# A change to a kernel

A Trainium2 kernel in Tile. Each change is traced through the code before it is run; then its result is given, and at the end why.

## The inputs

From the reference program:

~~~python
D_MODEL = 1024
BATCH = 1
SEQ = 512
DEPTH = 2
HEAD_DIM = 64
NSA_Q_HEADS = 6
NSA_KV_HEADS = 2
NSA_HPG = NSA_Q_HEADS // NSA_KV_HEADS
NSA_WIDTH = NSA_Q_HEADS * HEAD_DIM
N_BRANCH = 3
NSA_KV_COLS = N_BRANCH * 2 * NSA_KV_HEADS * HEAD_DIM
CMP_BLOCK = 32
CMP_STRIDE = 16
CMP_HIDDEN = 64
SEL_BLOCK = 64
SEL_TOP_N = 16
WINDOW = 512
FORCE_SCORE = 1.0e4
GLA_HEADS = 6
GLA_DK = 32
GLA_DV = 64
GLA_WIDTH = GLA_HEADS * GLA_DV
GLA_GATE_RANK = 16
GLA_GATE_NORM = 16.0
GLA_CHUNK = 64
POOL_WINDOWS = (2, 4, 8, 16)
POOL_GROUPS = 4
POOL_GROUP = 64
POOL_WIDTH = POOL_GROUPS * POOL_GROUP
MIX_WIDTH = NSA_WIDTH + GLA_WIDTH + POOL_WIDTH
SPLIT_SIZES = (NSA_WIDTH, NSA_KV_COLS, NSA_Q_HEADS * N_BRANCH,
               GLA_HEADS * GLA_DK, GLA_HEADS * GLA_DK, GLA_WIDTH, GLA_GATE_RANK, GLA_WIDTH,
               POOL_WIDTH)
P_IN = sum(SPLIT_SIZES)
D_FF = 4 * D_MODEL
ROPE_THETA = 500000.0
ROPE_DIM = HEAD_DIM // 4
Q_BLOCK = 128
SEL_Q_BLOCK = 32
LN_EPS = 1e-5
NA_QC = 16
def setup_inputs(seed=0):
    out = dict(first_inputs(seed))
    for name, value in second_inputs(seed + 1).items():
        if name != "x":
            out[name + "_2"] = value
    return out
def setup_inputs(seed=0):
    import zlib
    import numpy as np
    out = dict(_drawn_inputs(seed))
    spreads = {}
    factors = {'cmp_pos': 8.815,
     'gla_w_gate2': 2.931,
     'gla_b_gate': 8.0,
     'gla_norm_g': 22.282,
     'pool_scale': 25.904,
     'b_sink_2': 8.0}
    for name, (base, spread) in spreads.items():
        noise = np.random.default_rng([zlib.crc32(name.encode()), seed]).standard_normal(out[name].shape)
        drawn = base * np.exp(spread * noise) if base else spread * noise
        out[name] = __import__('jax').numpy.asarray(drawn.astype(out[name].dtype))
    for name, factor in factors.items():
        out[name] = (out[name] * factor).astype(out[name].dtype)
    return out
~~~

## The kernel

This version passes the check below. Parts that the changes do not touch are left out, as marked.

~~~python
from contextlib import ExitStack
import numpy as np
import concourse.bacc as _bacc
import concourse.bass as bass
import concourse.tile as _tile
from concourse import mybir
from concourse._compat import with_exitstack
from concourse.bass_utils import run_bass_kernel_spmd
F32 = mybir.dt.float32
F32R = mybir.dt.float32r
BF16 = mybir.dt.bfloat16
I32 = mybir.dt.int32
AF = mybir.ActivationFunctionType
OP = mybir.AluOpType
AX = mybir.AxisListType
PSUM = bass.MemoryType.PSUM
S, D = 512, 1024
NT = S // 128
KT = D // 128
ALPHA = 4 ** 0.25
NEG = -1e30
FF1, FF2 = 4096, 2816
P_IN = 2594
GLA0 = 1170
POOL_W = (2, 4, 8, 16)
RAW, WHL = 3, 4
XRAW, XWHL = 3, 2
RS1 = 1 + 3.2e-7
HP = 300
HPA = 100
OMM, SMM = 0, 0
HT, HF, HN = 1, 1, 5
AF_ = (0, 1, 4, 5)
AR = (0, 1, 2, 3)
HPB = 300
POPS = (1, 1, 2, 2)
POPB = 2
# ... lines 38 to 41 left out
    def rope(tok):
        ang = (tok.astype(f)[:, :, None] * inv).astype(f).astype(np.float64)
        c, s = np.cos(ang).astype(f), np.sin(ang).astype(f)
        return np.concatenate([c, c], -1), np.concatenate([-s, s], -1)
# ... lines 46 to 80 left out
def dap(x, off, dims):
    return bass.AP(tensor=x.tensor, offset=x.offset + off, ap=[list(d) for d in dims])
@with_exitstack
def tile_kernel(ctx: ExitStack, tc, a, out, stop=None):
    nc = tc.nc
    pe, act, dve, pool_e, sp = nc.tensor, nc.scalar, nc.vector, nc.gpsimd, nc.sync
    def mk(es, name, bufs, space=None):
        kw = {"space": space} if space else {}
        return es.enter_context(tc.tile_pool(name=name, bufs=bufs, **kw))
# ... lines 90 to 93 left out
    def open_extra():
        es = ExitStack()
        extra.extend((mk(es, "xraw", XRAW), mk(es, "xwhl", XWHL)))
        es.callback(extra.clear)
        return es
# ... lines 99 to 107 left out
    cst = cp.tile([128, 384], F32, name="cst")
    sp.dma_start(cst, a["c_cst"])
    ident = cst[:, 0:128]
# ... lines 111 to 115 left out
    def axt(name="ax", pool=None):
        if pool is None:
            turn[0] += 1
            pool = (ax, sx)[turn[0] % 2]
        return pool.tile([128, 512], F32, tag="ax", name=name)
    def mmt(name="mm"):
        return mm.tile([128, 512], F32, tag="mm", name=name)
    def split(h, l, src):
        act.copy(h, src)
        dve.tensor_tensor(l, src, h, OP.subtract)
    def unit(srcs, shape, gk=None):
# ... lines 127 to 132 left out
        raw = rp.tile([128, 1024], F32, tag="raw", name="raw")
# ... lines 134 to 140 left out
        wh = wp.tile([128, 1024], F32R, tag="wh", name="wh")[:, :2 * n]
        wl = wp.tile([128, 1024], F32R, tag="wl", name="wl")[:, :2 * n]
# ... lines 143 to 154 left out
        return (wh.rearrange("p (a b) -> p a b", a=2), wl.rearrange("p (a b) -> p a b", a=2))
    def mm3(ps, sh, sl, mh, ml, start, stop):
        pe.matmul(ps, sh, mh, start=start, stop=False)
        pe.matmul(ps, sl, mh, start=False, stop=False)
        pe.matmul(ps, sh, ml, start=False, stop=stop)
    def rsqrt(src, n, mul, eps):
        x = s_p.tile([128, n], F32, tag="rsx", name="rsx")
        dve.tensor_scalar(x, src, mul, eps, op0=OP.mult, op1=OP.add)
        return rsqrt_of(x, n)
    def rsqrt_of(x, n, post=1.0):
        y, b, xa, xb = (s_p.tile([128, n], F32, tag="rs" + i, name="rs" + i) for i in "ybpq")
# ... lines 166 to 177 left out
    def bcast_row(row_ap, n, tag="g"):
        t = g_p.tile([128, n], F32, tag=tag, name=tag)
        sp.dma_start(t, dap(row_ap, 0, [[0, 128], [1, n]]))
        return t
    gT = cp.tile([128, KT, 24], F32, name="gT")
    def load_gains():
        grow = t_p.tile([24, D], F32, tag="t4", name="grow")
        sp.dma_start(grow[0:16, :], a["norm_g_2"].rearrange("l n d -> (l n) d"))
        for i, nm in enumerate(("ln1_g", "ln1_b", "ln2_g", "ln2_b")):
            sp.dma_start(grow[16 + 2 * i:18 + 2 * i, :], a[nm])
        def turned():
            gps = axt()
            for k in range(KT):
                pe.transpose(gps[:, k * 24:(k + 1) * 24], grow[:, k * 128:(k + 1) * 128], ident[:24, :24])
            dve.tensor_copy(gT.rearrange("p k n -> p (k n)"), gps[:, :KT * 24])
        later.append(turned)
    def load_mask(dst, c0):
        for c in range(0, dst.shape[1], 512):
            n = min(512, dst.shape[1] - c)
            v = t_p.tile([128, 512], F32, tag="gv", name="mskf")[:, :n]
            sp.dma_start(v, a["c_msk"][:, c0 + c:c0 + c + n])
            dve.tensor_copy(dst[:, c:c + n], v)
    def xT_tiles(p):
        return (p.tile([128, KT, S], F32R, tag="xh", name="xh"),
                p.tile([128, KT, S], F32R, tag="xl", name="xl"))
    def part_T(src, t, xT, k0, n):
        ps = axt().rearrange("p (j c) -> p j c", j=4)[:, :n]
        for j in range(n):
            pe.transpose(ps[:, j, :], src[:, j * 128:(j + 1) * 128], ident)
        split(xT[0][:, k0:k0 + n, t * 128:(t + 1) * 128], xT[1][:, k0:k0 + n, t * 128:(t + 1) * 128], ps)
    def to_T(src, t, xT, gi=None, bi=None):
        for q in range(2):
# ... lines 210 to 214 left out
            if gi is not None:
                v = t_p.tile([128, 4, 128], F32, tag="gv", name="gv")
# ... lines 217 to 223 left out
    def nat_tok(x, k, t):
        return x[:, k, t * 128:(t + 1) * 128]
    def perm_tok(x, k, t):
        return x[:, k, t:S:4]
    def gemm_T(xT, wsrc, shape, cons, sel=nat_tok, nk=KT, gi=None, pre=None):
        n = int(np.prod(shape[1:]))
        pss = [mm.tile([128, 512], F32, tag="mm", name="mm") for _ in range(NT)]
# ... lines 231 to 241 left out
    def gemm_steps(xT, wsrc, shape, cons, gi=None):
        n = int(np.prod(shape[1:]))
        us, pss = {}, {}
        def step(hf, ku):
# ... lines 246 to 251 left out
            for t in (2 * hf, 2 * hf + 1):
# ... lines 253 to 256 left out
                if ku == KT // 2 - 1:
                    cons(t, pss[t][:, :n])
        return [lambda hf=hf, ku=ku: step(hf, ku) for hf in range(2) for ku in range(KT // 2)]
    def cols(w, c0, n, ld):
        return lambda ku: dap(w, ku * 256 * ld + c0, [[ld, 128], [128 * ld, 2], [1, n]])
    def down_group(*args, **kw):
        for step in down_steps(*args, **kw):
            step()
    def down_steps(hid, w, row0, first, last, init, done, gi=None, us=None):
        us = {} if us is None else us
        def get(cc, u):
            r = row0 + u * 256
            if (cc, r) not in us:
                us[cc, r] = unit(dap(w, r * D + cc * 512, [[D, 128], [128 * D, 2], [1, 512]]), (2, 512),
                                 None if gi is None else (gi, r // 128))
            return us[cc, r]
        order = [(t, cc) for t in range(NT) for cc in range(2)] if last else \
                [(t, cc) for cc in range(2) for t in range(NT)]
        def step(t, cc):
            ps = mm.tile([128, 512], F32, tag="mm", name="mm")
            for f, (hh, hl) in enumerate(hid):
                wh, wl = get(cc, f // 2)
                mm3(ps, hh[:, t * 128:(t + 1) * 128], hl[:, t * 128:(t + 1) * 128],
                    wh[:, f % 2], wl[:, f % 2], f == 0, f == len(hid) - 1)
            sl = slice(cc * 512, cc * 512 + 512)
            if first:
                init(t, cc, sl, ps)
            else:
                dve.tensor_tensor(acc[t][:, sl], acc[t][:, sl], ps, OP.add)
            if last and cc == 1:
                done(t)
        return [lambda t=t, cc=cc: step(t, cc) for t, cc in order]
    def tiles(C, k0, k1):
        return [(C[0][:, k, :], C[1][:, k, :]) for k in range(k0, k1)]
    acc = [None] * NT
    h = [None] * NT
    def new_acc(t):
        acc[t] = a_p.tile([128, D], F32, tag="acc", name="acc")
    def init_res(t, cc, sl, ps):
        if cc == 0:
            new_acc(t)
        dve.scalar_tensor_tensor(acc[t][:, sl], h[t][:, sl], ALPHA, ps, op0=OP.mult, op1=OP.add)
    def init_copy(t, cc, sl, ps):
        if cc == 0:
            new_acc(t)
        act.copy(acc[t][:, sl], ps)
    def layer_norm(t, xT, gi, bi, g_b, b_b):
        st = s_p.tile([128, 12], F32, tag="bn", name="bn")
        mv = s_p.tile([128, 2], F32, tag="mv", name="mv")
        for q in range(2):
            dve.bn_stats(st[:, q * 6:q * 6 + 6], acc[t][:, q * 512:(q + 1) * 512])
        dve.bn_aggr(mv, st)
        if xT is None:
            dve.scalar_tensor_tensor(h[t], acc[t], mv[:, 0:1], g_b, op0=OP.subtract, op1=OP.mult)
            r = rsqrt(mv[:, 1:2], 1, 1.0, 1e-5)
            dve.scalar_tensor_tensor(h[t], h[t], r, b_b, op0=OP.mult, op1=OP.add)
            return
        r = rsqrt(mv[:, 1:2], 1, 1.0, 1e-5)
        dve.tensor_scalar(h[t], acc[t], mv[:, 0:1], r, op0=OP.subtract, op1=OP.mult)
        to_T(h[t], t, xT, gi, bi)
        def rest():
            dve.tensor_tensor(h[t], h[t], g_b, OP.mult)
            dve.tensor_tensor(h[t], h[t], b_b, OP.add)
        later.append(rest)
    later = []
    def run_later():
        for f in later:
            f()
        later.clear()
    def rms(src, post=1.0):
        ss = s_p.tile([128, 2], F32, tag="ss", name="ss")
        for q in range(2):
            scr = t_p.tile([128, 512], BF16, tag="gv", name="scr")
            act.activation(scr, src[:, q * 512:(q + 1) * 512], AF.Square, scale=D ** -0.5, accum_out=ss[:, q:q + 1])
        x = s_p.tile([128, 1], F32, tag="rsx", name="rsx")
        dve.scalar_tensor_tensor(x, ss[:, 0:1], 1e-6, ss[:, 1:2], op0=OP.add, op1=OP.add)
        return rsqrt_of(x, 1, post)
    def rms_T(t, xT):
        r = rms(h[t])
        xn = acc[t]
        for q in range(2):
            mark["act"] = act.activation(xn[:, q * 512:(q + 1) * 512], h[t][:, q * 512:(q + 1) * 512], AF.Copy,
                                         scale=r)
        if t == HT:
            hold[:] = [()] * HF + [(mark["dve"].ins, mark["act"].ins)] * HN
        to_T(xn, t, xT)
    def rms_add(t, y, g_b, post):
        yg = t_p.tile([128, D], F32, tag="t4", name="yg")
        r = rms(y, post)
        for q in range(2):
            sl = slice(q * 512, q * 512 + 512)
            dve.tensor_tensor(yg[:, sl], y[:, sl], g_b[:, sl], OP.mult)
        for q in range(2):
            sl = slice(q * 512, q * 512 + 512)
            dve.scalar_tensor_tensor(h[t][:, sl], yg[:, sl], r, h[t][:, sl], op0=OP.mult, op1=OP.add)
    def finish():
        for t in range(NT):
            sp.dma_start(out[t * 128:(t + 1) * 128, :], h[t])
    def hid_slot(C, s, f):
        return C[0][:, s * 4 + f, :], C[1][:, s * 4 + f, :]
    def ffn1(l, xT, C, tmp_p, done):
        w = a["w_up"][l]
        def up(g, halves):
            pss = [mm.tile([128, 512], F32, tag="mm", name="mm") for _ in range(4)]
            us = [None] * 4
            for hf in range(halves):
                n = S // halves
                ts = slice(hf * n, hf * n + n)
                for ku in range(4):
                    if hf == 0:
# ... lines 367 to 369 left out
                    for f in range(4):
                        fs_ = slice(f * 128, f * 128 + 128)
                        for j in range(2):
                            k = ku * 2 + j
# ... lines 374 to 379 left out
            for f in range(4):
                rl = tmp_p.tile([128, S], F32, tag="rl", name="rl")
# ... lines 382 to 384 left out
                split(hh, hl, rl)
                hid.append((hh, hl))
            return hid
        def dn(g, hid):
            down_group(hid, a["w_down"][l], g * 512, g == 0, g == G - 1, init_res, done)
        G = FF1 // 512
        prev = None
        for g in range(G):
            cur = up(g, 2 if g == 0 else 1)
            run_later()
            if prev is not None:
                dn(g - 1, prev)
            prev = cur
        dn(G - 1, prev)
    def ffn2(l, e, xT, C, tmp_p, done, gi):
        w = a["ffn_wi_2"][l, e]
        ld = 2 * FF2
        def up(c, halves, g, f0):
            pss = [mm.tile([128, 512], F32, tag="mm", name="mm") for _ in range(4)]
            us = [None] * 4
            for hf in range(halves):
                n = S // halves
                ts = slice(hf * n, hf * n + n)
                for ku in range(4):
                    if hf == 0:
                        us[ku] = unit([dap(w, (ku * 256 + i * 128) * ld + c * 256,
                                           [[ld, 128], [FF2, 2], [1, 256]]) for i in range(2)], (2, 2, 256), (gi, 2 * ku))
                    wh, wl = us[ku]
                    for i, c0 in enumerate((0, 256, 128, 384)):
                        fs_ = slice(c0, c0 + 128)
                        for j in range(2):
                            k = ku * 2 + j
# ... lines 417 to 422 left out
            for f in range(2):
                sg = tmp_p.tile([128, S], F32, tag="rl", name="rl")
# ... lines 425 to 427 left out
                split(hh, hl, sg)
                hid.append((hh, hl))
            return hid
        groups = [[0], [1, 2], [3, 4], [5, 6], [7, 8], [9, 10]]
        def dn(g, hid):
            down_group(hid, a["ffn_wo_2"][l, e], groups[g][0] * 256, g == 0, g == len(groups) - 1,
                       init_copy, done)
        prev = None
        for g, cs in enumerate(groups):
            cur = []
            for c in cs:
                cur += up(c, 2 if c == 0 else 1, g, len(cur))
            if prev is not None:
                dn(g - 1, prev)
            prev = cur
        dn(len(groups) - 1, prev)
    def rope(x, tab, t, nh, p):
        c, s = tab
        t1 = p.tile([128, 12, 16], F32, tag="rp1", name="rp1")[:, :nh]
        t2 = p.tile([128, 12, 16], F32, tag="rp2", name="rp2")[:, :nh]
        cb = c[:, t:t + 1, :].to_broadcast([128, nh, 16])
        sb = s[:, t:t + 1, :]
        dve.tensor_tensor(t1, x[:, :, 0:16], cb, OP.mult)
        dve.tensor_tensor(t2[:, :, 0:8], x[:, :, 8:16], sb[:, :, 0:8].to_broadcast([128, nh, 8]), OP.mult)
        dve.tensor_tensor(t2[:, :, 8:16], x[:, :, 0:8], sb[:, :, 8:16].to_broadcast([128, nh, 8]), OP.mult)
        dve.tensor_tensor(x[:, :, 0:16], t1, t2, OP.add)
    def headT(src):
        ps = axt()
        for t in range(NT):
            pe.transpose(ps[:64, t * 128:(t + 1) * 128], src(t), ident)
        return ps[:64]
    def stack_q(p, src, q=None, **kw):
        ps = headT(src)
        if q is None:
            q = p.tile([128, S], F32R, **kw)
        act.copy(q[0:64], ps)
        dve.tensor_tensor(q[64:128], ps, q[0:64], OP.subtract)
        return q
    def stack_k(p, src, nm, **kw):
        ps = headT(src)
        kh = p.tile([128, S], F32R, name=nm + "h", **{k: v + "h" for k, v in kw.items()})
        kl = p.tile([128, S], F32R, name=nm + "l", **{k: v + "l" for k, v in kw.items()})
        for x in (0, 64):
            act.copy(kh[x:x + 64], ps)
            dve.tensor_tensor(kl[x:x + 64], ps, kh[0:64], OP.subtract)
        return kh, kl
    def scores(ps, q, k, qs, ks):
        pe.matmul(ps, q[:, qs], k[0][:, ks], start=True, stop=False)
        pe.matmul(ps, q[:, qs], k[1][:, ks], start=False, stop=True)
    def softmax_pt(s_list, m, p_p, sc=0.125, tpool=None, width=512):
        nm = s_p.tile([128, 1], F32, tag="nm", name="nm")
        dve.tensor_scalar(nm, m, -sc, None, op0=OP.mult)
        blocks = []
        for i, s in enumerate(s_list):
            n = s.shape[-1]
            pr = p_p.tile([128, width], F32, tag="P", name="P")[:, :n]
            act.activation(pr, s, AF.Exp, bias=nm, scale=sc)
            tp = axt("tp", tpool)
            for b in range(n // 128):
                pe.transpose(tp[:, b * 128:(b + 1) * 128], pr[:, b * 128:(b + 1) * 128], ident)
            pt = p_p.tile([128, width], F32, tag="PT", name="PT")[:, :n]
            (act.copy if i % 2 == 0 else dve.tensor_copy)(pt, tp[:, :n])
            blocks += [pt[:, b * 128:(b + 1) * 128] for b in range(n // 128)]
        return blocks, nm
    def mixer1(l, xT, done, pre):
        ms = ExitStack()
# ... lines 494 to 501 left out
        nq = mp.tile([128, NT, 6, 64], F32, name="nq")
        nk0 = mp.tile([128, NT, 384], F32, name="nk0")
        nkw = mp.tile([128, NT, 128], F32, name="nkw")
        gat = mp.tile([128, NT, 18], F32, name="gat")
        v65 = mp.tile([128, NT, 2, 2, 65], F32, name="v65")
        msk = mp.tile([128, 512], BF16, name="msk")
        G = gp.tile([128, NT, 1424], F32, name="G")
        def up(c0, n, pre=None):
            gemm_T(xT, cols(w, GLA0 + c0, n, P_IN), (2, n), lambda t, ps: act.copy(G[:, t, c0:c0 + n], ps), pre=pre)
            run_later()
        up(0, 512, pre)
# ... lines 513 to 515 left out
        cg = gp.tile([128, 452], F32, name="cg")
        sp.dma_start(cg, a["c_gla"][:, 0:452])
        pb = []
        for e in range(2):
            x = t_p.tile([128, D], F32, tag="t4", name="pb")[:, :576]
            sp.dma_start(x, a["c_gla"][:, 580 + 576 * e:1156 + 576 * e])
            pb.append(x.rearrange("p (g c) -> p g c", g=4))
        cmpm = mp.tile([128, NT, 32], F32, name="cmpm")
        sp.dma_start(cmpm.rearrange("p t n -> p (t n)"), a["c_gla"][:, 452:580])
# ... lines 525 to 527 left out
        w2b = gp.tile([17, 192], F32, name="w2b")
        sp.dma_start(w2b[0:16, :], a["gla_w_gate2"][l])
        sp.dma_start(w2b[16:17, :], a["gla_b_gate"][l:l + 1])
        wpl = gp.tile([128, 2, 128], F32, name="wpl")
# ... lines 532 to 535 left out
        gb = g_p.tile([128, D], F32, tag="g", name="gb")
# ... lines 537 to 543 left out
        for gp2 in range(2):
# ... lines 545 to 552 left out
            pT = t_p.tile([128, 4, 128], F32, tag="gv", name="pT").rearrange("p a b -> p (a b)")
# ... lines 554 to 562 left out
        lrT = t_p.tile([128, D], F32, tag="t4", name="lrT")[:17, :S]
        pool_e.memset(lrT, 1.0)
        act.copy(lrT[0:16, :], tp[:16, :])
        gkk = gp.tile([128, NT, 192], F32, name="gkk")
        mn = gp.tile([128, NT, 192], F32, name="mn")
# ... lines 568 to 577 left out
        ke = gp.tile([128, NT, 192], F32, name="ke")
# ... lines 579 to 592 left out
        dec = gp.tile([96, NT, 2, 2], F32, name="dec")
# ... lines 594 to 600 left out
        qdT = gp.tile([96, 2, S], F32, name="qdT")
# ... lines 602 to 612 left out
        aTs = [gp.tile([128, 3, 128], F32, name=f"aT{i}") for i in range(3)]
# ... lines 614 to 616 left out
        osq = gp.tile([128, NT, 6], F32, name="osq")
        for t in range(NT):
# ... lines 619 to 636 left out
            for c in range(2):
# ... lines 638 to 649 left out
                dsm = t_p.tile([128, 2, 256], F32, tag="gv", name="dsm")[:96, :, :192]
# ... lines 651 to 653 left out
                else:
                    ns = gt.tile([96, 2, 192], F32, tag="st", name="st")
# ... lines 656 to 659 left out
            sq = t_p.tile([128, D], F32, tag="t4", name="osq2")[:, :384]
# ... lines 661 to 668 left out
        def c_q(t, ps):
            act.copy(nq[:, t].rearrange("p h d -> p (h d)"), ps)
            rope(nq[:, t], rope_nat, t, 6, mp)
        def c_k0(t, ps):
            act.copy(nk0[:, t], ps)
            rope(nk0[:, t, 0:128].rearrange("p (g d) -> p g d", g=2), rope_nat, t, 2, mp)
            rope(nk0[:, t, 256:384].rearrange("p (g d) -> p g d", g=2), rope_nat, t, 2, mp)
        def c_v(t, ps):
            act.copy(nkw[:, t], ps[:, 128:256])
            rope(nkw[:, t].rearrange("p (g d) -> p g d", g=2), rope_nat, t, 2, mp)
            act.copy(v65[:, t, 0, :, 0:64], ps[:, 0:128].rearrange("p (g d) -> p g d", g=2))
            act.copy(v65[:, t, 1, :, 0:64], ps[:, 256:384].rearrange("p (g d) -> p g d", g=2))
            act.copy(gat[:, t], ps[:, 384:402])
# ... lines 682 to 685 left out
        ns = ExitStack()
        npl = mk(ns, "nsa", 1)
        pp_ = mk(ns, "nsp", 3)
        p2_ = mk(ns, "nsq", 2)
        om = nq.rearrange("p t h d -> p t (h d)")
        w1 = []
        for v in range(2):
            x = t_p.tile([128, D], F32, tag="t4", name="w1").rearrange("p (i c) -> p i c", i=16)
            sp.dma_start(x, a["cmp_w1"][l, v].rearrange("(i p) c -> p i c", p=128))
            w1.append(x)
        w2 = npl.tile([64, 2, 64], F32, name="w2")
        sp.dma_start(w2, a["cmp_w2"][l].rearrange("v p c -> p v c"))
        cpos = npl.tile([64, 2, 64], F32, name="cpos")
        for v in range(2):
            sp.dma_start(cpos[:, v, :], a["cmp_pos"][l].rearrange("v n d -> (v n) d"))
        tp = axt()
        pe.transpose(tp[:, :64], cpos.rearrange("p x d -> p (x d)"), ident[:64, :64])
        posT = npl.tile([128, 2, 16], F32, name="posT")
        tpv = tp[:, :64].rearrange("p (v i x) -> p v i x", v=2, i=16)
# ... lines 705 to 707 left out
        for v in range(2):
            k2 = g_p.tile([128, D], F32, tag="g", name="k2").rearrange("p (g c) -> p g c", g=2)
            for g in range(2):
                ps = axt()
                for t in range(NT):
                    pe.transpose(ps[:64, t * 128:(t + 1) * 128],
                                 nk0[:, t, v * 128 + g * 64:v * 128 + g * 64 + 64], ident)
                act.copy(k2[0:64, g, :], ps[0:64, :])
                dve.tensor_copy(k2[64:128, g, 0:S - 1], ps[0:64, 1:S])
            hp = axt()
            for i in range(16):
                pe.matmul(hp[:64, 0:62], w1[v][:, i], k2[:, :, 2 * i:2 * i + 481:16], start=i == 0, stop=i == 15)
            for i in range(16):
                pe.matmul(hp[:64, 62:63], w1[v][:, i], posT[:, v, i:i + 1], start=i == 0, stop=i == 15)
            pc = npl.tile([64, 1], F32, name=f"pc{v}")
            dve.tensor_copy(pc, hp[:64, 62:63])
            x = npl.tile([64, 2, 32], F32, name=f"gx{v}")
            th = npl.tile([64, 2, 32], F32, name=f"gt{v}")
            pool_e.memset(x, 0.0)
            dve.tensor_scalar(x[:, :, 0:31], hp[:64, 0:62].rearrange("p (g n) -> p g n", g=2), pc, None, op0=OP.add)
            xf, tf = x.rearrange("p g n -> p (g n)"), th.rearrange("p g n -> p (g n)")
            dve.tensor_tensor(tf, xf, xf, OP.mult)
# ... lines 730 to 733 left out
            dve.tensor_tensor(x, x, th, OP.mult)
            kv2.append(x)
        kcp = axt()
        kch = npl.tile([128, 64], F32R, name="kch")
        kcl = npl.tile([128, 64], F32R, name="kcl")
        w2d = npl.tile([64, 2, 64], F32, name="w2d")
# ... lines 740 to 743 left out
        split(kch, kcl, kcp[:, :64])
        vcb = npl.tile([96, 2, 3, 65], F32, name="vcb")
        pool_e.memset(vcb, 0.0)
        vrep = npl.tile([64, 2, 3, 32], F32, name="vrep")
        for x in range(3):
            dve.tensor_copy(vrep[:, :, x, :], kv2[1])
        vcp = axt()
        for g in range(2):
            pe.matmul(vcp[:96, g * 64:(g + 1) * 64], vrep[:, g].rearrange("p x n -> p (x n)"), w2[:, 1],
                      start=True, stop=True)
        for x in range(3):
            r = slice(32 * x, 32 * x + 32)
            act.copy(vcb[r, :, x, 0:64], vcp[r, 0:128].rearrange("p (g d) -> p g d", g=2))
            pool_e.memset(vcb[r, :, x, 64:65], 1.0)
        def kst(b, x, o):
            return [stack_k(npl, lambda t, g=g: x[:, t, o + g * 64:o + g * 64 + 64], f"k{b}{g}") for g in range(2)]
        qT = [stack_q(npl, lambda t, g=g, x=x: nq[:, t, g * 3 + x], name=f"q{g}{x}") for g in range(2) for x in range(3)]
        kT = [kst(0, nk0, 256)]
        def gate(t, br):
            return gat[:, t].rearrange("p (h b) -> p h b", b=3)[:, :, br]
        def combine(t, br, op):
            ov = op[:, :390].rearrange("p (h d) -> p h d", h=6)
            dn = s_p.tile([128, 6], F32, tag="dn", name="dn")
            dve.tensor_scalar(dn, ov[:, :, 64], 1e-30, None, op0=OP.max)
            dve.reciprocal(dn, dn)
            if br:
                dve.tensor_tensor(dn, dn, gate(t, br), OP.mult)
            fb = dn[:, :, None].to_broadcast([128, 6, 64])
            mo = om[:, t].rearrange("p (h d) -> p h d", h=6)
            if br == 0:
                dve.tensor_tensor(mo, ov[:, :, 0:64], fb, OP.mult)
            else:
                tm = p2_.tile([128, 6, 64], F32, tag="cmb", name="cmb")
                dve.tensor_tensor(tm, ov[:, :, 0:64], fb, OP.mult)
                dve.tensor_tensor(mo, mo, tm, OP.add)
        for u in range(2):
            sps = axt().rearrange("p (h n) -> p h n", n=32)[:, :12]
            for v in range(2):
                t = 2 * u + v
                for hd in range(6):
                    g = hd // 3
                    scores(sps[:, v * 6 + hd, :], qT[hd], (kch, kcl), slice(t * 128, (t + 1) * 128),
                           slice(g * 32, g * 32 + 32))
            sc = t_p.tile([128, D], F32, tag="t4", name="sc")[:, :384].rearrange("p (h n) -> p h n", n=32)
            for v in range(2):
# ... lines 789 to 791 left out
            mx = s_p.tile([128, 12], F32, tag="mx6", name="mx6")
            dve.tensor_reduce(mx, sc, AX.X, OP.max)
            dve.tensor_scalar(mx, mx, NEG * 0.1, None, op0=OP.max)
            dve.tensor_tensor(sc, sc, mx[:, :, None].to_broadcast([128, 12, 32]), OP.subtract)
            act.activation(sc, sc, AF.Exp, scale=0.125)
            tp = axt()
            for i in range(4):
                pe.transpose(tp[:96, i * 128:(i + 1) * 128], sc[:, 3 * i:3 * i + 3].rearrange("p h n -> p (h n)"),
                             ident)
            pc = t_p.tile([128, 4, 128], F32, tag="gv", name="pcT")[:96]
            act.copy(pc.rearrange("p g c -> p (g c)"), tp[:96, :])
# ... lines 803 to 816 left out
        fill = down_steps(tiles(xT, 4, KT), a["w_out"][l], 512, True, False, init_res, None)
        kT.append(kst(1, nkw, 0))
        for t in range(NT):
            mo = om[:, t].rearrange("p (h d) -> p h d", h=6)
            dve.tensor_tensor(mo, mo, gate(t, 0)[:, :, None].to_broadcast([128, 6, 64]), OP.mult)
        last = down_steps(tiles(xT, 0, 4), a["w_out"][l], 0, False, True, None, done)
        for t in range(NT):
            tsl = slice(t * 128, (t + 1) * 128)
            nb = t + 1
            for br in range(2):
                with tc.high_priority(offset=HP):
                    op = mmt("o")
                    nh = (3, 2, 1, 1)[t]
                    for h0 in range(0, 6, nh):
                        n = nb * 128
                        sps = axt("s", sx)
                        m = s_p.tile([128, nh], F32, tag="m", name="m")
                        for i in range(nh):
                            si = sps[:, i * n:(i + 1) * n]
                            scores(si, qT[h0 + i], kT[br][(h0 + i) // 3], tsl, slice(0, n))
                            dve.tensor_tensor_reduce(si, si, msk[:, 512 - n:], 1.0, -3e38, OP.add, OP.max, m[:, i:i + 1])
                        nm = s_p.tile([128, nh], F32, tag="nm", name="nm")
                        dve.tensor_scalar(nm, m, -0.125, None, op0=OP.mult)
                        pr = pp_.tile([128, 512], F32, tag="P", name="P")
                        for i in range(nh):
                            act.activation(pr[:, i * n:(i + 1) * n], sps[:, i * n:(i + 1) * n], AF.Exp,
                                           bias=nm[:, i:i + 1], scale=0.125)
                        tp = axt("tp", ax)
                        for b in range(nh * nb):
                            pe.transpose(tp[:, b * 128:(b + 1) * 128], pr[:, b * 128:(b + 1) * 128], ident)
                        pt = pp_.tile([128, 512], F32, tag="PT", name="PT")
                        act.copy(pt[:, :nh * n], tp[:, :nh * n])
# ... lines 849 to 864 left out
    def mixer_a(xT, gi, done):
        ms = ExitStack()
        mp = mk(ms, "amx", 1)
        ap_ = mk(ms, "ap", 2)
        w = a["a_wqkv_2"][0]
        ld = 4608
        v65 = mp.tile([128, 3, NT, 8, 65], F32, name="av65")
        for g in range(3):
            pool_e.memset(v65[:, g, :, :, 64:65], 1.0)
        msk = mp.tile([128, 772], BF16, name="amsk")
        load_mask(msk, 896)
        for t in range(NT):
            new_acc(t)
        ob = list(acc)
        def init_same(t, cc, sl, ps):
            act.copy(acc[t][:, sl], ps)
        def mix_T(x, src):
            ps = axt()
            for r_ in range(NT):
                pe.transpose(ps[:, r_ * 128:(r_ + 1) * 128], src(r_), ident)
            split(xT[0][:, x, :].rearrange("p (s r) -> p r s", r=4), xT[1][:, x, :].rearrange("p (s r) -> p r s", r=4),
                  ps.rearrange("p (r s) -> p r s", r=4))
        def c_kg0(t, ps):
            k = ob[t][:, 512:1024]
            act.copy(k, ps)
            rope(k.rearrange("p (h d) -> p h d", h=8), rope_nat, t, 8, mp)
        gemm_T(xT, cols(w, 1536, 512, ld), (2, 512), c_kg0, gi=gi)
        for g in range(3):
            gemm_T(xT, cols(w, 3072 + 512 * g, 512, ld), (2, 512),
                   lambda t, ps, g=g: act.copy(v65[:, g, t, :, 0:64], ps.rearrange("p (h d) -> p h d", h=8)),
                   sel=nat_tok if g == 0 else perm_tok, gi=gi)
        for hp in range(4):
            q3 = mp.tile([128, NT, 3, 128], F32, tag="q3", name="q3")
            k2 = mp.tile([128, NT, 2, 128], F32, tag="k2", name="k2")
            def c_q3(t, ps, q3=q3):
                act.copy(q3[:, t], ps.rearrange("p (g c) -> p g c", g=3))
                rope(q3[:, t].rearrange("p g (h d) -> p (g h) d", h=2), rope_perm, t, 6, mp)
            def c_k2(t, ps, k2=k2):
                act.copy(k2[:, t], ps.rearrange("p (g c) -> p g c", g=2))
                rope(k2[:, t].rearrange("p g (h d) -> p (g h) d", h=2), rope_perm, t, 4, mp)
            def seg(c0, ng):
                return lambda ku: [dap(w, (ku * 256 + i * 128) * ld + c0, [[ld, 128], [512, ng], [1, 128]])
                                   for i in range(2)]
            gemm_T(xT, seg(hp * 128, 3), (2, 3, 128), c_q3, sel=perm_tok, gi=gi)
            gemm_T(xT, seg(2048 + hp * 128, 2), (2, 2, 128), c_k2, sel=perm_tok, gi=gi)
            def T4(src):
                ps = axt()
                for t in range(NT):
                    pe.transpose(ps[:, t * 128:(t + 1) * 128], src(t), ident)
                return ps
            def plain(ps, nm, e):
                x = mp.tile([128, S], F32, tag=nm, name=nm)
                e(x, ps)
                return x
            q0 = [stack_q(ap_, lambda t, x=x: q3[:, t, 0, x * 64:x * 64 + 64], tag="aq", name="aq") for x in range(2)]
            k0 = [stack_k(ap_, lambda t, x=x: ob[t][:, 512 + hp * 128 + x * 64:576 + hp * 128 + x * 64], "ak", tag="ak")
                  for x in range(2)]
            qg = [plain(T4(lambda t, g=g: q3[:, t, g]), f"qg{g}", act.copy) for g in (1, 2)]
            kg = [plain(T4(lambda t, g=g: k2[:, t, g]), f"kg{g}", dve.tensor_copy) for g in (0, 1)]
            alone = hp == 3
            if alone:
                ol = mp.tile([128, NT, 128], F32, name="ol")
                for x in range(3):
                    mix_T(x, lambda r_, x=x: ob[r_][:, x * 128:(x + 1) * 128])
                wo, us = a["a_wo_2"][0], {}
                fill = down_steps(tiles(xT, 0, 2), wo, 0, True, False, init_same, None, us=us)
                fill = [fill[i] for i in AF_]
            for r_ in range(NT):
                if alone:
                    if fill and r_ in AR:
                        fill.pop(0)()
                with tc.high_priority(offset=HPA):
                    tsl = slice(r_ * 128, r_ * 128 + 128)
                    op = mmt("o") if alone and OMM else axt("o", ax)
                    for x in range(2):
                        hd = hp * 2 + x
                        rr = slice(64 * x, 64 * x + 64)
                        s0 = mmt() if alone and SMM else axt("s", sx)
                        scores(s0, q0[x], k0[x], tsl, slice(0, S))
                        s1 = axt("s", sx)[:, :256]
                        for g in range(2):
                            pe.matmul(s1[:, g * 128:(g + 1) * 128], qg[g][rr, tsl], kg[g][rr, tsl],
                                      start=True, stop=True)
                        m0 = s_p.tile([128, 1], F32, tag="m0", name="m0")
                        m = s_p.tile([128, 1], F32, tag="m", name="m")
                        dve.tensor_tensor_reduce(s0, s0, msk[:, 3 - r_:515 - r_], 1.0, -3e38, OP.add, OP.max, m0)
                        dve.tensor_tensor_reduce(s1, s1, msk[:, 516:772], 1.0, m0, OP.add, OP.max, m)
                        pts, _ = softmax_pt([s0, s1], m, ap_, tpool=ax)
                        vs = [v65[:, 0, j, hd, :] for j in range(NT)] + [v65[:, 1, r_, hd, :], v65[:, 2, r_, hd, :]]
                        for j in range(6):
                            pe.matmul(op[:, x * 65:x * 65 + 65], pts[j], vs[j], start=j == 0, stop=j == 5)
                    dn = s_p.tile([128, 2], F32, tag="dn", name="dn")
                    ov = op[:, :130].rearrange("p (h d) -> p h d", h=2)
                    dve.reciprocal(dn, ov[:, :, 64])
                    dst = ol[:, r_] if alone else ob[r_][:, hp * 128:(hp + 1) * 128]
                    dve.tensor_tensor(dst.rearrange("p (h d) -> p h d", h=2), ov[:, :, 0:64],
                                      dn[:, :, None].to_broadcast([128, 2, 64]), OP.mult)
        mix_T(3, lambda r_: ol[:, r_])
        late = down_steps(tiles(xT, 2, 4), wo, 256, False, True, None, done, us=us)[:4]
        late += down_steps(tiles(xT, 0, 4), wo, 0, True, True, init_same, done, us=us)[4:]
# ... lines 965 to 967 left out
    def mixer_b(xT, gi, C, done):
        ms = ExitStack()
        mp = mk(ms, "bmx", 1)
        bp = mk(ms, "bp", 3)
        bk = mk(ms, "bks", 2)
        w = a["b_wqkv_2"][0]
        ld = 1536
        v65 = mp.tile([128, NT, 4, 65], F32, name="bv65")
        pool_e.memset(v65[:, :, :, 64:65], 1.0)
        msk = mp.tile([128, 384], BF16, name="bmsk")
        load_mask(msk, 512)
        snk = mp.tile([128, 16], F32, name="snk")
        sp.dma_start(snk, dap(a["b_sink_2"], 0, [[0, 128], [1, 16]]))
        snk8 = mp.tile([128, 16], F32, name="snk8")
        dve.tensor_scalar(snk8, snk, 8.0, None, op0=OP.mult)
        kk = t_p.tile([128, D], F32, tag="t4", name="bk").rearrange("p (t c) -> p t c", t=NT)
        def c_kv(t, ps):
            act.copy(kk[:, t], ps[:, 0:256])
            act.copy(v65[:, t, :, 0:64], ps[:, 256:512].rearrange("p (h d) -> p h d", h=4))
            rope(kk[:, t].rearrange("p (h d) -> p h d", h=4), rope_nat, t, 4, mp)
        gemm_T(xT, cols(w, 1024, 512, ld), (2, 512), c_kv, gi=gi)
        qs = [mp.tile([128, NT, 2, 4, 64], F32, name=f"bq{kp}") for kp in range(2)]
        def c_q(t, ps, qq):
            act.copy(qq[:, t].rearrange("p y x d -> p (y x d)"), ps)
            rope(qq[:, t].rearrange("p y x d -> p (y x) d"), rope_nat, t, 8, mp)
        gemm_T(xT, cols(w, 0, 512, ld), (2, 512), lambda t, ps: c_q(t, ps, qs[0]), gi=gi)
        fill = gemm_steps(xT, cols(w, 512, 512, ld), (2, 512), lambda t, ps: c_q(t, ps, qs[1]), gi=gi)
        for kp in range(2):
            qq = qs[kp]
            with tc.high_priority(offset=HPB):
                kT = [stack_k(bk, lambda t, y=y: kk[:, t, (2 * kp + y) * 64:(2 * kp + y) * 64 + 64], "bk", tag="bk")
                      for y in range(2)]
                qT = [[stack_q(None, lambda t, y=y, x=x: qq[:, t, y, x], C[y][:, kp * 4 + x, :]) for y in range(2)]
                      for x in range(4)]
            for i in range(16):
                if True:
                    x, t = (i // 4, i % 4) if kp == 0 else (i % 4, i // 4)
                    with tc.high_priority(offset=HPB):
                        tsl = slice(t * 128, (t + 1) * 128)
                        j0, j1 = max(0, t - 1), min(NT - 1, t + 1)
                        nb = j1 - j0 + 1
                        mo = 128 * (j0 - t + 1)
                        op = mmt("o")
                        es = s_p.tile([128, 2], F32, tag="es", name="es")
                        for y in range(2):
                            hd = (2 * kp + y) * 4 + x
                            sps = axt("s", sx)[:, :nb * 128]
                            ks = slice(j0 * 128, (j1 + 1) * 128)
                            scores(sps, qT[x][y], kT[y], tsl, ks)
                            m = s_p.tile([128, 1], F32, tag="m", name="m")
                            dve.tensor_tensor_reduce(sps, sps, msk[:, mo:mo + nb * 128], 1.0, snk8[:, hd:hd + 1],
                                                     OP.add, OP.max, m)
                            pts, nm = softmax_pt([sps], m, bp, tpool=ax, width=384)
                            act.activation(es[:, y:y + 1], snk[:, hd:hd + 1], AF.Exp, bias=nm)
                            for j in range(nb):
                                pe.matmul(op[:, y * 65:y * 65 + 65], pts[j], v65[:, j0 + j, 2 * kp + y, :],
                                          start=j == 0, stop=j == nb - 1)
                        ov = op[:, :130].rearrange("p (y d) -> p y d", y=2)
                        dn = s_p.tile([128, 2], F32, tag="dn", name="dn")
                        dve.tensor_tensor(dn, ov[:, :, 64], es, OP.add)
                        dve.reciprocal(dn, dn)
                        dve.tensor_tensor(qq[:, t, :, x], ov[:, :, 0:64], dn[:, :, None].to_broadcast([128, 2, 64]),
                                          OP.mult)
                    if kp == 1 and x == 3:
                        with tc.high_priority(offset=HPB):
                            part_T(qq[:, t].rearrange("p y x d -> p (y x d)"), t, C, 4, 4)
                    if i % 2:
                        for _ in range(1 if kp == 0 else POPB):
                            if fill:
                                fill.pop(0)()
            if kp == 0:
                for t in range(NT):
                    part_T(qq[:, t].rearrange("p y x d -> p (y x d)"), t, C, 0, 4)
                fill = down_steps(tiles(C, 0, 4), a["b_wo_2"][0], 0, True, False, init_copy, None)
                last = down_steps(tiles(C, 4, KT), a["b_wo_2"][0], 512, False, True, None, done)
# ... lines 1043 to 1045 left out
    def ple(l, cur, nxt):
        ps_ = ExitStack()
        ep = mk(ps_, "ple", 1)
        pt = t_p.tile([128, D], F32, tag="t4", name="pt").rearrange("p (t c) -> p t c", t=NT)
        sp.dma_start(pt, a["p_2"][l, 0].rearrange("(t p) c -> p t c", p=128))
        pT = (ep.tile([128, 2, S], F32R, name="pTh"), ep.tile([128, 2, S], F32R, name="pTl"))
        for k in range(2):
            ps = axt()
            for t in range(NT):
                pe.transpose(ps[:, t * 128:(t + 1) * 128], pt[:, t, k * 128:(k + 1) * 128], ident)
            split(pT[0][:, k, :], pT[1][:, k, :], ps)
        g_b = bcast_row(a["norm_g_2"][l, 7], D)
        eu = []
        w = a["ple_gate_2"][l]
        down_group(tiles(cur, 0, 4), w, 0, True, False, init_copy, None, 8 * l + 6)
        gate = down_steps(tiles(cur, 4, KT), w, 512, False, True, None, lambda t: None, 8 * l + 6)
        for i, f in enumerate(gate):
            t, cc = divmod(i, 2)
            if len(eu) <= cc:
                eu.append(unit(cols(a["ple_proj_2"][l], cc * 512, 512, D)(0), (2, 512)))
            wh, wl = eu[cc]
            ps = mmt()
# ... lines 1068 to 1073 left out
            if cc == 1:
                rms_add(t, acc[t], g_b, 1.0)
                if nxt is not None:
                    rms_T(t, nxt)
                else:
                    for q in range(2):
                        sl = slice(q * 512, q * 512 + 512)
                        sp.dma_start(out[t * 128:(t + 1) * 128, sl], h[t][:, sl])
        ps_.close()
    CA = xT_tiles(x_p)
    for t in range(NT):
        h[t] = h_p.tile([128, D], F32, tag="h", name="h")
        if t == 0:
            sp.dma_start(h[t], a["x"][0, t * 128:(t + 1) * 128, :])
    def first(t):
        if t == 0:
            for u in range(1, NT):
                sp.dma_start(h[u], a["x"][0, u * 128:(u + 1) * 128, :])
        to_T(h[t], t, CA)
    def open_C():
        cs, es = ExitStack(), ExitStack()
        C = xT_tiles(mk(cs, "xT2", 1))
        es.enter_context(open_extra())
        return cs, es, C, mk(es, "ftmp", 2)
    for l in range(2):
        gbs = []
        def done0(t):
            if not gbs:
                gbs.extend((bcast_row(a["ln1_g"][l], D), bcast_row(a["ln1_b"][l], D)))
            layer_norm(t, CA, 16 + l, 18 + l, *gbs)
# ... lines 1104 to 1106 left out
        def done(t):
            layer_norm(t, CA if l == 0 else None, 20 + l, 22 + l, g_b2, b_b2)
            if l == 1:
                rms_T(t, CA)
# ... lines 1111 to 1121 left out
    def done01(t):
        rms_add(t, acc[t], g_b1, 0.5)
        rms_T(t, CA)
# ... lines 1125 to 1130 left out
    def done02(t):
        rms_add(t, acc[t], g_b3, 1.0)
        rms_T(t, CA)
# ... lines 1134 to 1136 left out
    def done03(t):
        rms_add(t, acc[t], g_b5, 0.5)
        rms_T(t, CA)
# ... lines 1140 to 1142 left out
    def done11(t):
        rms_add(t, acc[t], g_b11, 0.5)
        rms_T(t, CB)
# ... lines 1146 to 1151 left out
    def done12(t):
        rms_add(t, acc[t], g_b13, 1.0)
        rms_T(t, CB)
# ... lines 1155 to 1159 left out
    def done13(t):
        rms_add(t, acc[t], g_b15, 0.5)
        rms_T(t, CB)
# ... lines 1163 to 1166 left out
_NAMES = ("x", "w_in", "cmp_pos", "cmp_w1", "cmp_w2", "gla_w_gate2", "gla_b_gate", "gla_norm_g", "pool_w",
# ... lines 1168 to 1170 left out
def kernel(x, w_in, cmp_pos, cmp_w1, cmp_w2, gla_w_gate2, gla_b_gate, gla_norm_g, pool_w, pool_scale,
# ... lines 1172 to 1178 left out
    aps = {n: nc.dram_tensor(n, v.shape, mybir.dt.from_np(v.dtype), kind="ExternalInput").ap()
           for n, v in ins.items()}
    o = nc.dram_tensor("out_0_dram", (1, S, D), F32, kind="ExternalOutput").ap()
# ... lines 1182 to 1188 left out
~~~

## The check

Each version is built for the chip and then run in the instruction-level simulator with its race detector on. The run must end, and the outputs must be finite and agree with the reference within bounds. A version can fail by a data race, a semaphore race, a deadlock, NaN or inf, wrong values, a read of memory that it has not written, or a refusal by the build. The simulator fills memory that was never written with NaN and refuses most reads of bytes that still belong to an earlier tile. Tile gives a tile its slot at its first write; tiles of one tag take their slots in the order in which the code first writes them, while other ready work may be reordered; a deadlock over slots is found when the kernel is built.

## Change 1, to the kernel above

~~~diff
--- before.py
+++ after.py
@@ -343,9 +343,7 @@
     def rms_add(t, y, g_b, post):
         yg = t_p.tile([128, D], F32, tag="t4", name="yg")
         r = rms(y, post)
-        for q in range(2):
-            sl = slice(q * 512, q * 512 + 512)
-            dve.tensor_tensor(yg[:, sl], y[:, sl], g_b[:, sl], OP.mult)
+        dve.tensor_tensor(yg, y, g_b, OP.mult)
         for q in range(2):
             sl = slice(q * 512, q * 512 + 512)
             dve.scalar_tensor_tensor(h[t][:, sl], yg[:, sl], r, h[t][:, sl], op0=OP.mult, op1=OP.add)
@@ -454,23 +452,29 @@
     def headT(src):
         ps = axt()
         for t in range(NT):
-            pe.transpose(ps[:64, t * 128:(t + 1) * 128], src(t), ident)
-        return ps[:64]
-    def stack_q(p, src, q=None, **kw):
+            pe.transpose(ps[:, t * 128:(t + 1) * 128], src(t), ident)
+        return ps
+    def stack_q(src, tile):
         ps = headT(src)
-        if q is None:
-            q = p.tile([128, S], F32R, **kw)
-        act.copy(q[0:64], ps)
-        dve.tensor_tensor(q[64:128], ps, q[0:64], OP.subtract)
-        return q
-    def stack_k(p, src, nm, **kw):
+        qs = []
+        for x in range(2):
+            q = tile(x)
+            a, b = slice(64 * x, 64 * x + 64), slice(64 - 64 * x, 128 - 64 * x)
+            act.copy(q[a], ps[a])
+            dve.tensor_tensor(q[b], ps[a], q[a], OP.subtract)
+            qs.append(q)
+        return qs
+    def stack_k(src, tile):
         ps = headT(src)
-        kh = p.tile([128, S], F32R, name=nm + "h", **{k: v + "h" for k, v in kw.items()})
-        kl = p.tile([128, S], F32R, name=nm + "l", **{k: v + "l" for k, v in kw.items()})
-        for x in (0, 64):
-            act.copy(kh[x:x + 64], ps)
-            dve.tensor_tensor(kl[x:x + 64], ps, kh[0:64], OP.subtract)
-        return kh, kl
+        ks = []
+        for x in range(2):
+            kh, kl = tile(x, "h"), tile(x, "l")
+            a = slice(64 * x, 64 * x + 64)
+            for y in (0, 64):
+                act.copy(kh[y:y + 64], ps[a])
+                dve.tensor_tensor(kl[y:y + 64], ps[a], kh[a], OP.subtract)
+            ks.append((kh, kl))
+        return ks
     def scores(ps, q, k, qs, ks):
         pe.matmul(ps, q[:, qs], k[0][:, ks], start=True, stop=False)
         pe.matmul(ps, q[:, qs], k[1][:, ks], start=False, stop=True)
@@ -756,8 +760,12 @@
             act.copy(vcb[r, :, x, 0:64], vcp[r, 0:128].rearrange("p (g d) -> p g d", g=2))
             pool_e.memset(vcb[r, :, x, 64:65], 1.0)
         def kst(b, x, o):
-            return [stack_k(npl, lambda t, g=g: x[:, t, o + g * 64:o + g * 64 + 64], f"k{b}{g}") for g in range(2)]
-        qT = [stack_q(npl, lambda t, g=g, x=x: nq[:, t, g * 3 + x], name=f"q{g}{x}") for g in range(2) for x in range(3)]
+            return stack_k(lambda t: x[:, t, o:o + 128],
+                           lambda g, part: npl.tile([128, S], F32R, name=f"k{b}{g}{part}"))
+        qT = []
+        for i in range(0, 6, 2):
+            qT += stack_q(lambda t: nq[:, t, i:i + 2].rearrange("p h d -> p (h d)"),
+                          lambda x: npl.tile([128, S], F32R, name=f"q{i + x}"))
         kT = [kst(0, nk0, 256)]
         def gate(t, br):
             return gat[:, t].rearrange("p (h b) -> p h b", b=3)[:, :, br]
@@ -916,9 +924,9 @@
                 x = mp.tile([128, S], F32, tag=nm, name=nm)
                 e(x, ps)
                 return x
-            q0 = [stack_q(ap_, lambda t, x=x: q3[:, t, 0, x * 64:x * 64 + 64], tag="aq", name="aq") for x in range(2)]
-            k0 = [stack_k(ap_, lambda t, x=x: ob[t][:, 512 + hp * 128 + x * 64:576 + hp * 128 + x * 64], "ak", tag="ak")
-                  for x in range(2)]
+            q0 = stack_q(lambda t: q3[:, t, 0], lambda x: ap_.tile([128, S], F32R, tag="aq", name="aq"))
+            k0 = stack_k(lambda t: ob[t][:, 512 + hp * 128:640 + hp * 128],
+                         lambda x, part: ap_.tile([128, S], F32R, tag="ak" + part, name="ak"))
             qg = [plain(T4(lambda t, g=g: q3[:, t, g]), f"qg{g}", act.copy) for g in (1, 2)]
             kg = [plain(T4(lambda t, g=g: k2[:, t, g]), f"kg{g}", dve.tensor_copy) for g in (0, 1)]
             alone = hp == 3
@@ -995,10 +1003,15 @@
         for kp in range(2):
             qq = qs[kp]
             with tc.high_priority(offset=HPB):
-                kT = [stack_k(bk, lambda t, y=y: kk[:, t, (2 * kp + y) * 64:(2 * kp + y) * 64 + 64], "bk", tag="bk")
-                      for y in range(2)]
-                qT = [[stack_q(None, lambda t, y=y, x=x: qq[:, t, y, x], C[y][:, kp * 4 + x, :]) for y in range(2)]
-                      for x in range(4)]
+                kT = stack_k(lambda t: kk[:, t, kp * 128:kp * 128 + 128],
+                             lambda x, part: bk.tile([128, S], F32R, tag="bk" + part, name="bk"))
+                qT = [[None, None] for _ in range(4)]
+                for x in (0, 2):
+                    for y in range(2):
+                        for z, q in enumerate(stack_q(
+                                lambda t: qq[:, t, y, x:x + 2].rearrange("p x d -> p (x d)"),
+                                lambda z: C[y][:, kp * 4 + x + z, :])):
+                            qT[x + z][y] = q
             for i in range(16):
                 if True:
                     x, t = (i // 4, i % 4) if kp == 0 else (i % 4, i // 4)
~~~

### Trace

1. The hunks, in the order of the diff.
   - `rms_add`: two 512-wide multiplies into `yg` (tag "t4") become one 1024-wide multiply.
   - `headT`: each transpose now fills all 128 partitions of `ps` (tag "ax", one bank) and `ps` is returned whole.
   - `stack_q`: takes a `tile` callback, returns two tiles, and mirrors the halves for `x = 1`.
   - `stack_k`: takes a `tile` callback and returns two `(kh, kl)` pairs, with slice `a` naming both the source rows and the `kh` rows subtracted.
   - `mixer1`: `kst` and `qT` pass 128 columns per call; tile names are `k{b}{g}{part}` and `q{i + x}`.
   - `mixer_a`: `q0`, `k0` on tags "aq", "akh", "akl".
   - `mixer_b`: `kT` on tags "bkh", "bkl"; `qT` is written into slices of `C`.

2. `rms_add`: `dve.tensor_tensor(yg, y, g_b, OP.mult)`. `yg` is [128, 1024] F32, `y` is `acc[t]` of the same shape, and `g_b` is passed by callers as a row broadcast to D columns. All are in SBUF and start at partition 0, so both inputs share a start quadrant. The two later `scalar_tensor_tensor` halves read `yg`, which is fully written by then. The same bytes are produced, so this hunk is sound.

3. `headT` shapes. `pe.transpose(ps[:, t * 128:(t + 1) * 128], src(t), ident)` needs `src(t)` to be [128, 128]. In `kst`, `x[:, t, o:o + 128]` is that: `nk0` has 384 columns with o = 256, and `nkw` has 128 columns with o = 0. `nq[:, t, i:i + 2]` is 2 × 64 adjacent columns. `q3[:, t, 0]` is 128 wide. `ob[t][:, 512 + hp * 128:640 + hp * 128]` ends at 1024 for hp = 3. `kk[:, t, kp * 128:kp * 128 + 128]` ends at 256. `qq[:, t, y, x:x + 2]` is 2 × 64. Four transposes fill 512 fp32 columns, exactly 2 KiB, one bank. Rows 0..63 hold the first head and rows 64..127 the second.

4. `stack_q`, first trip, x = 0: `a` = 0:64, `b` = 64:128. `act.copy(q[a], ps[a])` writes the rounded part at 0..63. `dve.tensor_tensor(q[b], ps[a], q[a], OP.subtract)` reads rows 0..63, just written, and writes 64..127.
   Last trip, x = 1: `a` = 64:128, `b` = 0:64. The copy writes 64..127, and the subtract reads 64..127 and writes 0..63. Does the swapped order hurt `scores`? The contraction runs over 128 partitions, and each `k` tile is meant to hold the same 64 rows twice, so high and low parts may sit in either half. Only one subtract input is in PSUM, which is what the Trainium skill's PSUM page allows for VectorE. Every `q` read follows its write, so the Q side is settled.

5. `stack_k`, x = 0: `a` = 0:64. For y = 0, `act.copy(kh[y:y + 64], ps[a])` writes `kh` 0..63, then the subtract reads `kh[0:64]` and writes `kl` 0..63. For y = 64, the copy writes `kh` 64..127 and the subtract again reads `kh[0:64]`. All reads are covered.

6. `stack_k`, x = 1: `kh, kl = tile(x, "h"), tile(x, "l")` makes new tiles, and `a` = 64:128.
   - y = 0: `act.copy(kh[0:64], ps[64:128])` writes `kh` rows 0..63 only.
   - Then `dve.tensor_tensor(kl[0:64], ps[64:128], kh[64:128], OP.subtract)` runs. Who has written `kh[64:128]` of this tile? The only other writer is the y = 64 copy, which is the next statement pair.
   - y = 64: `act.copy(kh[64:128], ps[64:128])`, then `kl[64:128]` from `kh[64:128]`, which is correct.
   So at y = 0 the subtract reads 64 rows × 512 columns of `kh` before any write of them.

7. Could scheduling rescue it by running the y = 64 copy first? Dependencies follow the order of the code: the subtract at y = 0 is an earlier reader of `kh[64:128]`, so the later copy is a write after that read and must wait for it. The read therefore always meets the old bytes. Nor does the tile callback fill anything: `npl.tile([128, S], F32R, name=f"k{b}{g}{part}")` only names a tile, and the same holds for the `ap_` and `bk` callbacks.

8. The first place met is `kT = [kst(0, nk0, 256)]` in `mixer1` at layer 0, with g = 1 and tile `k01h`. Its pool `npl` is opened after the GLA section. Whether its bytes were used by an earlier pool depends on lines 682 to 685, which are left out. Either case is bad: earlier bytes belong to another tile, and untouched bytes are NaN fill. `kst(1, nkw, 0)` repeats it in tile `k11h`.

9. The other calls. In `mixer_a`, `ak` tiles rotate over two slots of tag "akh", and x = 1 has the same early read for every hp. In `mixer_b` the two "bkh" tiles do the same for each kp. Slot counts are unchanged: two "aq", two "akh" and two "akl" live per hp against `bufs` of 2, so no slot wait is introduced. The lambdas capture `i`, `x` and `y`, but each is called before its loop variable moves. The local `a` inside both helpers hides the dictionary only there, where it is not used. `qT[x + z][y] = q` fills all eight entries for x = 0 and 2.

10. Forecast. One fault was found, certain on every schedule: for the second head, `kl[0:64]` is computed from `kh[64:128]` before that half is copied. It should be met first at `k01h`, as a read of bytes that this tile has not written. If those bytes were untouched until then the symptom could instead be named NaN, and finite stale values come third. The expected report is a read of unwritten memory or of another tile's data.

Verdict before the run: it reads memory that it has not written, or goes out of bounds (chance of passing: 3 in 100).

### Result

The version read memory that it had not written, or went out of bounds.

~~~text
RuntimeError: Attempt to read data for sbuf tensor k01h_1512 (id: 193) accessed memory that's potentially conflicting with
  - G_120 (line 512, id: 24)
  - cg_317 (line 520, id: 39)
~~~

## Trying a fix

Step 6 found this fault and step 8 its first tile: k01h_1512 (id 193) is `kh` for x = 1. The bytes it lacks still belong to G_120 (line 512, id 24) and cg_317 (line 520, id 39). `kh[a]` must be copied before either subtract.

~~~diff
--- before.py
+++ after.py
@@ -471,5 +471,5 @@
             kh, kl = tile(x, "h"), tile(x, "l")
             a = slice(64 * x, 64 * x + 64)
-            for y in (0, 64):
+            for y in (64 * x, 64 - 64 * x):
                 act.copy(kh[y:y + 64], ps[a])
                 dve.tensor_tensor(kl[y:y + 64], ps[a], kh[a], OP.subtract)
~~~

For x = 0 the order stays 0, 64. For x = 1 it becomes 64, 0, so `kh[64:128]` is copied before both subtracts read it, in all three mixers. Both halves of `kh` and `kl` are still written, and no tile or instruction is added. The remaining risk is a fault that the early stop hid, such as the mirrored halves of `stack_q`, but `scores` sums over both halves, so a pass is likely. Chance of passing: 90 in 100.

The patched version passed the check.

The run confirms that visiting 64 first for x = 1 removes the early read, in the simulator and not on a chip. The patch cures the fault: it swaps two half-tile trips, adds no instruction and gives up no part of the change. Reading `kh[y:y + 64]` in the subtract would be another place to mend, untested here. One line serves all three mixers, and the pass covers them together.

## Why change 1 failed

Most reads of bytes that still belong to an earlier tile are refused; the rule comes from the check's text. Before the change both trips subtracted `kh[0:64]`, the half that the first trip had just copied.

A chip would be harmed too: by the code, `kl[0:64]` would be the projected rows minus stale data of the GLA part, and `scores` feeds it to its second matmul (not run).

The trace in hindsight. The forecast was right. Step 6 decided it by asking who had written `kh[64:128]` at y = 0, and step 7 closed the escape through reordering. Recounted: the last `mixer_a` slice ends at 512 + 3·128 + 128 = 1024, four 128-column fp32 transposes fill 2048 bytes, and `qT` in `mixer_b` gets 2·2·2 = 8 entries. Step 8 left open, for want of the lines left out, whether the bytes had an earlier owner; the message settles that they had. The repeats in steps 8 and 9 (`k11h`, "akh", "bkh") come from the same loop, and the patched version changes that loop for all of them. The pass also agrees, in the simulator only, with the slot count of step 9 and the mirrored Q halves of step 4.

To carry over. When a helper that fills a tile half by half is generalised so that the half read back varies, run each value of the outer index and check that the half read is written first.
